# A change to a kernel

A Trainium2 kernel in raw Bass for eight cores. Each change is traced through the code before it is run; then its result is given, and at the end why.

## The reference

~~~python
import jax, jax.numpy as jnp
from jax import lax
import numpy as np
D_MODEL = 2048
BATCH = 16
SEQ = 2048
DEPTH = 2
WIDTH_POOL = D_MODEL // 4
WIDTH_CONV = (3 * D_MODEL) // 8
WIDTH_SGU = D_MODEL - WIDTH_POOL - WIDTH_CONV
POOL_WINDOWS = (2, 4, 8, 16)
N_POOL_GROUPS = len(POOL_WINDOWS)
POOL_GROUP_DIM = WIDTH_POOL // N_POOL_GROUPS
CONV_WIDTH = 31
N_SGU_HEADS = 6
SGU_HEAD_DIM = WIDTH_SGU // N_SGU_HEADS
CHUNK = 128
D_FF = 4 * D_MODEL
IN_WIDTH = WIDTH_POOL + 2 * WIDTH_CONV + 2 * WIDTH_SGU
N_MOD = 6
LN_EPS = 1e-5
ALPHA = (2.0 * DEPTH) ** 0.25
BETA = (8.0 * DEPTH) ** -0.25
MOD_INIT = 0.5
kernel_name = 'hybrid_pool_conv_sgu_deepnorm_block'
def _layer_norm(x, g, b):
    xf = x.astype(jnp.float32)
    mu = jnp.mean(xf, axis=-1, keepdims=True)
    var = jnp.mean(jnp.square(xf - mu), axis=-1, keepdims=True)
    y = (xf - mu) * lax.rsqrt(var + LN_EPS)
    return (y * g.astype(jnp.float32) + b.astype(jnp.float32)).astype(x.dtype)
def _causal_mean_minus_self(a, window):
    S = a.shape[1]
    af = a.astype(jnp.float32)
    cs = jnp.cumsum(af, axis=1)
    lagged = jnp.pad(cs, ((0, 0), (window, 0), (0, 0)))[:, :S]
    count = jnp.minimum(jnp.arange(1, S + 1, dtype=jnp.float32), float(window))
    mean = (cs - lagged) / count[None, :, None]
    return (mean - af).astype(a.dtype)
def _pool_mixer(a, w_grp, ls):
    B, S, _ = a.shape
    a = a.reshape(B, S, N_POOL_GROUPS, POOL_GROUP_DIM)
    pooled = jnp.stack([_causal_mean_minus_self(a[:, :, g], w) for g, w in enumerate(POOL_WINDOWS)], axis=2)
    y = jnp.einsum('bsgc,gcd->bsgd', pooled, w_grp)
    return y.reshape(B, S, WIDTH_POOL) * ls
def _conv_module(val, gate, conv_w, conv_b, ln_g, ln_b):
    h = val * jax.nn.sigmoid(gate)
    h = lax.conv_general_dilated(
        h, conv_w[:, None, :].astype(h.dtype), window_strides=(1,),
        padding=[(CONV_WIDTH - 1, 0)],
        dimension_numbers=('NWC', 'WIO', 'NWC'),
        feature_group_count=WIDTH_CONV) + conv_b
    h = _layer_norm(h, ln_g, ln_b)
    return jax.nn.silu(h)
def _sgu(z, w_s, b_s, ln_g, ln_b):
    z = jax.nn.gelu(z, approximate=False)
    u, v = jnp.split(z, 2, axis=-1)
    v = _layer_norm(v, ln_g, ln_b)
    B, S, _ = v.shape
    n_chunks = S // CHUNK
    v = v.reshape(B, n_chunks, CHUNK, N_SGU_HEADS, SGU_HEAD_DIM)
    mask = jnp.tril(jnp.ones((CHUNK, CHUNK), dtype=w_s.dtype))
    v = jnp.einsum('hts,bnshd->bnthd', w_s * mask, v) + b_s.T[:, :, None]
    return u * v.reshape(B, S, WIDTH_SGU)
def setup_inputs(seed: int = 0) -> dict:
    key = jax.random.key(seed)
    ks = jax.random.split(key, 24)
    f32 = jnp.float32
    nrm = lambda k, shape, s: jax.random.normal(k, shape, f32) * s
    L, D = DEPTH, D_MODEL
    return {
        'x': nrm(ks[0], (BATCH, SEQ, D), 1.0),
        'c': nrm(ks[1], (BATCH, D), 1.0),
        'w_mod': nrm(ks[2], (L, D, N_MOD * D), MOD_INIT * D ** -0.5),
        'b_mod': nrm(ks[3], (L, N_MOD * D), 0.02),
        'w_in': nrm(ks[4], (L, D, IN_WIDTH), D ** -0.5),
        'w_pool': nrm(ks[5], (L, N_POOL_GROUPS, POOL_GROUP_DIM, POOL_GROUP_DIM), POOL_GROUP_DIM ** -0.5),
        'ls_pool': 1.0 + nrm(ks[6], (L, WIDTH_POOL), 0.02),
        'conv_w': nrm(ks[7], (L, CONV_WIDTH, WIDTH_CONV), CONV_WIDTH ** -0.5),
        'conv_b': nrm(ks[8], (L, WIDTH_CONV), 0.02),
        'ln_conv_g': 1.0 + nrm(ks[9], (L, WIDTH_CONV), 0.02),
        'ln_conv_b': nrm(ks[10], (L, WIDTH_CONV), 0.02),
        'w_sgu': nrm(ks[11], (L, N_SGU_HEADS, CHUNK, CHUNK), CHUNK ** -0.5),
        'b_sgu': 1.0 + nrm(ks[12], (L, N_SGU_HEADS, CHUNK), 0.02),
        'ln_sgu_g': 1.0 + nrm(ks[13], (L, WIDTH_SGU), 0.02),
        'ln_sgu_b': nrm(ks[14], (L, WIDTH_SGU), 0.02),
        'w_out': nrm(ks[15], (L, D, D), BETA * D ** -0.5),
        'ln_mix_g': 1.0 + nrm(ks[16], (L, D), 0.02),
        'ln_mix_b': nrm(ks[17], (L, D), 0.02),
        'w_ff1': nrm(ks[18], (L, D, D_FF), D ** -0.5),
        'w_ff2': nrm(ks[19], (L, D_FF, D), BETA * D_FF ** -0.5),
        'ln_ff_g': 1.0 + nrm(ks[20], (L, D), 0.02),
        'ln_ff_b': nrm(ks[21], (L, D), 0.02),
    }
def reference(x, c, w_mod, b_mod, w_in, w_pool, ls_pool, conv_w, conv_b, ln_conv_g, ln_conv_b,
              w_sgu, b_sgu, ln_sgu_g, ln_sgu_b, w_out, ln_mix_g, ln_mix_b,
              w_ff1, w_ff2, ln_ff_g, ln_ff_b):
    c_act = jax.nn.silu(c)
    split_at = [WIDTH_POOL, WIDTH_POOL + WIDTH_CONV, WIDTH_POOL + 2 * WIDTH_CONV]
    for l in range(DEPTH):
        mod = c_act @ w_mod[l] + b_mod[l]
        sh_m, sc_m, g_m, sh_f, sc_f, g_f = [m[:, None, :] for m in jnp.split(mod, N_MOD, axis=-1)]
        h = x * (1.0 + sc_m) + sh_m
        p = h @ w_in[l]
        a, val, gate, z = jnp.split(p, split_at, axis=-1)
        y_pool = _pool_mixer(a, w_pool[l], ls_pool[l])
        y_conv = _conv_module(val, gate, conv_w[l], conv_b[l], ln_conv_g[l], ln_conv_b[l])
        y_sgu = _sgu(z, w_sgu[l], b_sgu[l], ln_sgu_g[l], ln_sgu_b[l])
        y = jnp.concatenate([y_pool, y_conv, y_sgu], axis=-1) @ w_out[l]
        x = _layer_norm(ALPHA * x + g_m * y, ln_mix_g[l], ln_mix_b[l])
        h = x * (1.0 + sc_f) + sh_f
        f = jnp.square(jax.nn.relu(h @ w_ff1[l])) @ w_ff2[l]
        x = _layer_norm(ALPHA * x + g_f * f, ln_ff_g[l], ln_ff_b[l])
    return x
~~~

## The kernel

This version passes the check below. Parts that the changes do not touch are left out, as marked.

~~~python
import numpy as np
import concourse.bass as bass
import concourse.mybir as mybir
from concourse.bass_utils import run_bass_kernel_spmd
from contextlib import ExitStack
F32 = mybir.dt.float32
BF16 = mybir.dt.bfloat16
U8 = mybir.dt.uint8
I32 = mybir.dt.int32
F32R = mybir.dt.float32r
AF = mybir.ActivationFunctionType
ALU = mybir.AluOpType
D = 2048
KC = 16
T = 512
L_ALL = 2
# ... lines 17 to 19 left out
CE = 2560
KE = 2048
NCV = 12
# ... lines 23 to 30 left out
U_A, U_GV, U_ZU, U_OUT, U_F1, U_F2 = 0, 2, 8, 11, 19, 51
NU = 83
# ... lines 33 to 42 left out
class Region:
    _all = {}
    def __init__(self, space, lo, hi, name=""):
        self.space, self.lo, self.hi, self.name = space, lo, hi, name
# ... lines 47 to 50 left out
        Region._all.setdefault(space, []).append(self)
    def overlaps(self):
        lst = Region._all[self.space]
        if self._ver != len(lst):
            self._ov = [o for o in lst if o.lo < self.hi and self.lo < o.hi]
# ... lines 56 to 61 left out
class K:
    def __init__(self, nc, es):
        self.nc, self.es = nc, es
        self.dry = False
        self.eng = {}
        for name, h in (("pe", nc.tensor), ("act", nc.scalar), ("dve", nc.vector),
                        ("pool", nc.gpsimd), ("sp", nc.sync)):
            self.eng[name] = Eng(h, self.newsem("e_" + name), is_pe=(name == "pe"))
    def newsem(self, name):
        return Sem(self.es.enter_context(self.nc.semaphore(name)))
    def _waits(self, E, reads, writes):
        deps = {}
        def add(tk):
            s, v = tk
            if deps.get(s, 0) < v:
# ... lines 77 to 87 left out
        for s, v in deps.items():
            if s is E.sem and E.is_pe:
                continue
            if E.known.get(s, 0) >= v:
# ... lines 92 to 94 left out
    def op(self, eng, fn, reads=(), writes=(), inc=True):
        if self.dry:
# ... lines 97 to 101 left out
        if inc:
            ins.then_inc(E.sem.h, 1)
            E.sem.count += 1
        for R in reads:
            if R.r.get(E.sem, 0) < v:
# ... lines 107 to 111 left out
    def dma(self, q, out, in_, reads, writes, sem, **kw):
        if self.dry:
            return None
        E = self.eng[q]
        self._waits(E, reads, writes)
        ins = E.h.dma_start(out=out, in_=in_, **kw)
        ins.then_inc(sem.h, 16)
        sem.count += 16
        for R in reads:
            R.r[sem] = sem.count
        for R in writes:
            R.w = (sem, sem.count)
            R.r = {}
        return ins
    def wait_final(self, s):
        if not self.dry:
            self.nc.scalar.wait_ge(s.h, s.count)
class Buf:
    def __init__(self, arena_ap, lo, nbytes, name):
        self.a, self.lo, self.nbytes, self.name = arena_ap, lo, nbytes, name
        self.reg = Region("sb", lo, lo + nbytes, name)
        self._subs = {}
    def v(self, dt, lo=0, n=None):
        esz = 4 if dt in (F32, I32, F32R) else (2 if dt == BF16 else 1)
        if n is None:
            n = (self.nbytes - lo) // esz
        return self.a[:, self.lo + lo:self.lo + lo + n * esz].bitcast(dt)
    def sub(self, lo, nbytes):
        key = (lo, nbytes)
        if key not in self._subs:
            self._subs[key] = Region("sb", self.lo + lo, self.lo + lo + nbytes, f"{self.name}[{lo}]")
        return self._subs[key]
class Bg:
    def __init__(self, items, s0, s1):
        self.items, self.s0, self.s1, self.done = items, s0, s1, 0
    def pump(self, i):
        want = len(self.items) * (i + 1 - self.s0) / float(self.s1 - self.s0)
        while self.done < len(self.items) and self.done < want:
            self.items[self.done]()
            self.done += 1
    def flush(self):
        while self.done < len(self.items):
            self.items[self.done]()
            self.done += 1
def build_program(npair):
    nc = bass.Bass("TRN2", target_bir_lowering=False, dynamic_dma_scratch_size=4096)
    ntile = 2 * npair
    def dram(name, shape, dt, kind):
        return nc.dram_tensor(name, shape, dt, kind=kind).ap()
    x_d = dram("x", [ntile * 128, KC * T], F32, "ExternalInput")
    y_d = dram("y", [ntile * 128, KC * T], F32, "ExternalOutput")
    wsl_d = dram("wsl", [L_ALL * NU * 128, UE], F32, "ExternalInput")
    wz_d = dram("wz", [L_ALL * 3 * 128, ZE], F32, "ExternalInput")
    wcv_d = dram("wcv", [L_ALL * NCV * 128, CE], F32, "ExternalInput")
# ... lines 166 to 170 left out
    wb_d = dram("wb", [L_ALL * NU * 128, UE], BF16, "Internal")
    wzb_d = dram("wzb", [L_ALL * 3 * 128, ZE], BF16, "Internal")
    wcvb_d = dram("wcvb", [L_ALL * NCV * 128, CE], BF16, "Internal")
    xp_d = dram("xp", [ntile * 128, KC * T], F32, "Internal")
    hs_d = dram("hs", [12 * 128, T], BF16, "Internal")
# ... lines 176 to 178 left out
    with es:
        k = K(nc, es)
        ARENA = 225088
        arena = es.enter_context(nc.sbuf_tensor("arena", [128, ARENA], U8))[:, :]
# ... lines 183 to 192 left out
        def alloc(name, nbytes):
            lo = (cur[0] + 63) // 64 * 64
            cur[0] = lo + nbytes
            assert cur[0] <= ARENA, (name, cur[0])
            return Buf(arena, lo, nbytes, name)
        X = [alloc("xA", 32768), alloc("xB", 32768)]
        HT = [alloc("hA", 16384), alloc("hB", 16384)]
        USIZE = 71168
        U0 = (cur[0] + 63) // 64 * 64
        UB = alloc("u", USIZE)
        H1 = [Buf(arena, U0, 32768, "h1A"), Buf(arena, U0 + 32768, 32768, "h1B")]
        uo = [U0]
        def ualloc(name, nbytes):
            lo = (uo[0] + 63) // 64 * 64
            uo[0] = lo + nbytes
            assert uo[0] <= U0 + USIZE, (name, uo[0] - U0)
            return Buf(arena, lo, nbytes, name)
        Y = [ualloc("yA", 16384), ualloc("yB", 16384)]
        HG = [ualloc("hgA", 48 * HW * 2), ualloc("hgB", 48 * HW * 2)]
        VLN = [ualloc("vlnA", 4 * 768 * 2), ualloc("vlnB", 4 * 768 * 2)]
        VGR = [ualloc(f"vg{i}", 1024) for i in range(2)]
        AT = [ualloc("aA", 576 * 4), ualloc("aB", 576 * 4)]
        HP = [ualloc("hpA", 1024), ualloc("hpB", 1024)]
        CO = [ualloc("co0", 1024), ualloc("co1", 1024)]
        RG = alloc("ring", RING)
        ACC = [alloc("accA", 2048), alloc("accB", 2048)]
        ACQ = [alloc("acqA", 2048), alloc("acqB", 2048)]
        SQ = [alloc(f"sq{i}", 2048) for i in range(2)]
        FT = [alloc(f"ft{i}", 576 * 4) for i in range(2)]
        ONEF = alloc("onef", 512)
        ONEB = alloc("oneb", 256)
        WMT = alloc("wmt", 768 * 2)
        WPB = alloc("wpb", 512 * 2)
        CH = alloc("ch", 768 * 4)
# ... lines 227 to 232 stand in the diff
        HPP = Buf(arena, HP[0].lo, 2048, "hpp")
        assert VGR[1].lo == VGR[0].lo + 1024 and HP[1].lo == HP[0].lo + 1024
        AHALO = alloc("ahalo", 2 * 64 * 4)
        HHALO = alloc("hhalo", 2 * 48 * 4 * 2)
        SMALL = [alloc(f"small{i}", 128) for i in range(8)]
        SM2 = alloc("sm2", 64)
        C2 = alloc("c2", 128)
        C2B = alloc("c2b", 64)
        BMD = alloc("bmd", NGC * 4)
        CST = alloc("cst", 16)
        ppo = {}
        o = 0
        for nm, n in PPN:
            ppo[nm] = (o, n)
            o += L_ALL * n
        def ppv(nm, l, i0=0, n=1):
            o, per = ppo[nm]
            a = o + l * per + i0
            return PP.v(F32)[:, a:a + n]
        csem = k.newsem("csem")
        NRS = 8
# ... lines 254 to 259 stand in the diff
        hwsem = [k.newsem(f"hw{i}") for i in range(2)]
        hrsem = [k.newsem(f"hr{i}") for i in range(12)]
        cwsem = [k.newsem(f"cw{i}") for i in range(2)]
        crsem = [k.newsem(f"cr{i}") for i in range(12)]
        cst = CST.v(F32)
        onef, oneb = ONEF.v(F32), ONEB.v(BF16)
        xT = [b_.v(F32).rearrange("p (k t) -> p k t", t=T) for b_ in X]
        hT = [b_.v(BF16).rearrange("p (k t) -> p k t", t=T) for b_ in HT]
        yT = [b_.v(BF16).rearrange("p (k t) -> p k t", t=T) for b_ in Y]
        h1T = [b_.v(BF16).rearrange("p (k t) -> p k t", t=T) for b_ in H1]
        UV = arena[:, U0:U0 + USIZE].bitcast(BF16)
        hg0 = HG[0].lo - U0
        assert HG[1].lo - HG[0].lo == 48 * HW * 2
        hg = UV[:, hg0 // 2:hg0 // 2 + 2 * 48 * HW].rearrange("p (b g t) -> p b g t", b=2, t=HW)
        vln = [b_.v(BF16).rearrange("p (b f) -> p b f", f=768) for b_ in VLN]
        aT = [b_.v(F32) for b_ in AT]
        ft = [b_.v(F32) for b_ in FT]
        a8s = [v.rearrange("q (p s) -> q p s", s=72) for v in aT]
        f8s = [v.rearrange("q (p s) -> q p s", s=72) for v in ft]
        sq = [b_.v(F32) for b_ in SQ]
        acc, acq = [b_.v(F32) for b_ in ACC], [b_.v(F32) for b_ in ACQ]
        wmt = WMT.v(BF16).rearrange("p (a t) -> p a t", t=128)
        wpb = WPB.v(BF16).rearrange("p (a t) -> p a t", t=128)
# ... lines 283 to 293 left out
        def yr(b, kc):
            return Y[b].sub(kc * 1024, 1024)
        def h1r(b, j):
            return H1[b].sub(j * 1024, 1024)
        def hgr(b, c):
            return HG[b].sub(c * 8 * HW * 2, 8 * HW * 2)
        SHM, S1M, GMA, SHF, S1F, GFA = range(6)
        def dsc(m, l, kc, b):
            a = ((l * 6 + m) * 16 + kc) * 2 + b
            return der[:, a:a + 1]
        def derr(m, l, kc):
            return DER.sub((l * 6 + m) * 128 + kc // 2 * 16, 16)
        dreg = {}
        def dr(kind, g):
            if (kind, g) not in dreg:
                n = len(dreg)
                dreg[(kind, g)] = Region("dram", n, n + 1, f"{kind}{g}")
            return dreg[(kind, g)]
        order = []
        fetched = {}
        ring = {}
        usz = {"w": UE * 2, "z": ZE * 2, "c": CE * 2, "m": UE * 2, "k": KE * 4}
# ... lines 316 to 325 stand in the diff
            while ring["issued"] < len(order):
                kind, g = order[ring["issued"]]
                n = usz[kind]
                spots = [s_ * SLOT for s_ in range(RING // SLOT) if all(a != s_ * SLOT for _, a in ring["live"])]
                if not spots:
                    return
                lo = min(spots, key=lambda a: ring["last"].get(a, -1))
                ring["last"][lo] = ring["issued"]
                i = ring["issued"]
                key = (lo, n)
                if key not in ring["bufs"]:
                    ring["bufs"][key] = Buf(arena, RG.lo + lo, n, f"w{lo}_{n}")
                buf = ring["bufs"][key]
                rows = slice(g * 128, (g + 1) * 128)
                s = i % NRS
                if kind == "m":
                    k.dma("pool", buf.v(BF16), wmod_d[rows, :], [], [buf.reg], ringsw[s], max_dma_last_dim=8192)
                elif kind == "k":
                    k.dma("sp", buf.v(F32), wk_d[rows, :], [], [buf.reg], ringsem[s])
                else:
# ... lines 346 to 352 stand in the diff
                            ring["st"][i] = (b_d[rows, :], kind, g, s)
                    else:
                        k.dma("sp", buf.v(BF16), b_d[rows, :], [dr(kind, g)], [buf.reg], ringsem[s])
                ring["live"].append((i, lo))
                ring["bufs"][i] = buf
                ring["issued"] += 1
        def w_get(kind, g):
            if k.dry:
                order.append((kind, g))
                return None
            i = ring["taken"]
            assert order[i] == (kind, g), (order[i], kind, g)
            ring_fill()
            assert ring["issued"] > i
            ring["taken"] += 1
            buf = ring["bufs"].pop(i)
            if i in ring["st"]:
                out, kind_, g_, s = ring["st"].pop(i)
                k.dma("sp", out, buf.v(BF16), [buf.reg], [dr(kind_, g_)], stsem[s])
            return i, buf
        def w_free(w):
            if k.dry:
                return
            ring["live"] = [e for e in ring["live"] if e[0] != w[0]]
            ring_fill()
        def precast(kind, g):
            w = w_get(kind, g)
            w_free(w)
        def mm16(wv, e0, wreg, rhs, rregs, bank, bankr, ks=range(KC)):
            n = len(ks)
            for i, kc in enumerate(ks):
                k.op("pe", lambda kc=kc, i=i: nc.tensor.matmul(
                    bank, lhsT=wv[:, e0 + kc * 128:e0 + kc * 128 + 128], rhs=rhs(kc), start=(i == 0),
                    stop=(i == n - 1)), [wreg, rregs(kc)], [bankr], inc=(i == n - 1))
        nop = lambda: None
        def setup():
            for buf, src in ((C2, c2_d), (BMD, bmod_d), (PP, pp_d)):
                k.dma("sp", buf.v(F32), src, [], [buf.reg], csem)
# ... lines 391 to 405 left out
        def setup2():
            k.op("pool", lambda: nc.gpsimd.iota(IOTA.v(I32, 0, 16), pattern=[[1, 8], [8, 2]], base=1,
                                                channel_multiplier=0), [], [IOTA.reg])
            k.op("dve", lambda: nc.vector.tensor_copy(out=IOTF.v(F32, 0, 16), in_=IOTA.v(I32, 0, 16)),
                 [IOTA.reg], [IOTF.reg])
            for g in range(4):
                k.op("dve", lambda g=g: nc.vector.tensor_scalar(
                    out=invc[:, g * 16:(g + 1) * 16], in0=IOTF.v(F32, 0, 16), scalar1=float(2 << g), scalar2=None,
                    op0=ALU.min), [IOTF.reg, INVC.reg], [INVC.reg])
            k.op("dve", lambda: nc.vector.reciprocal(out=invc, in_=invc), [INVC.reg], [INVC.reg])
        def layer_consts(l):
            w = w_get("k", l)
            if k.dry:
# ... lines 419 to 423 left out
            k.op("pool", lambda: nc.gpsimd.iota(IOTA.v(I32), pattern=[[1, 8], [8, 16]], base=0,
                                                channel_multiplier=0), [], [IOTA.reg])
            k.op("dve", lambda: nc.vector.tensor_copy(out=IOTF.v(F32), in_=IOTA.v(I32)), [IOTA.reg], [IOTF.reg])
            k.op("dve", lambda: nc.vector.scalar_tensor_tensor(
                out=wsm.rearrange("p (a t) -> p a t", t=128),
                in0=IOTF.v(F32).unsqueeze(1).to_broadcast([128, 6, 128]), scalar=PP.v(F32)[:, ROWI:ROWI + 1],
                in1=wsm.rearrange("p (a t) -> p a t", t=128), op0=ALU.is_ge, op1=ALU.mult),
                [IOTF.reg, PP.reg, r], [r])
# ... lines 432 to 443 left out
            w_free(w)
        def mod_unit(u):
            w = w_get("m", u)
            if k.dry:
                return
            wv = w[1].v(BF16)
            bank, bankr = nextbank()
            for c in range(2):
                for kc in range(KC):
                    e0 = (c * 16 + kc) * 128
                    k.op("pe", lambda c=c, kc=kc, e0=e0: nc.tensor.matmul(
                        bank[:, c * 2:c * 2 + 2], lhsT=wv[:, e0:e0 + 128], rhs=c2b[:, kc, :], start=(kc == 0),
                        stop=(kc == KC - 1)), [w[1].reg, C2B.reg], [bankr], inc=(kc == KC - 1))
            w_free(w)
# ... lines 458 to 467 left out
        def xsrc(ph, b, q):
            if ph[0] == "M" and ph[1] == 0:
                return x_d, []
            return xp_d, [dr("xp", (b * npair + ph[2]) * 4 + q)]
        def x_load(ph, b, q):
            r0 = (b * npair + ph[2]) * 128
            src, rr = xsrc(ph, b, q)
            k.dma("sp", X[b].v(F32, q * 8192, 2048), src[r0:r0 + 128, q * 2048:(q + 1) * 2048],
                  rr, [xr(b, q * 4 + j) for j in range(4)], x0sem[b * 4 + q])
        def x_park(ph, b, q):
            r0 = (b * npair + ph[2]) * 128
            last = ph[0] == "F" and ph[1] == L_ALL - 1
            k.dma("act", (y_d if last else xp_d)[r0:r0 + 128, q * 2048:(q + 1) * 2048], X[b].v(F32, q * 8192, 2048),
                  [xr(b, q * 4 + j) for j in range(4)],
                  [dr("y" if last else "xp", (b * npair + ph[2]) * 4 + q)], psem[b * 4 + q])
# ... lines 483 to 494 left out
        def hstream_items(ph):
            seq = [(b, kc) for b in range(2) for kc in range(KC)]
            msc, msh = (S1M, SHM) if ph[0] == "M" else (S1F, SHF)
            def ld(i):
                b, kc = seq[i]
                r0 = (b * npair + ph[2]) * 128
                src, rr = xsrc(ph, b, kc // 4)
                k.dma("sp", ft[i % 2][:, 0:T], src[r0:r0 + 128, kc * T:(kc + 1) * T],
# ... lines 503 to 529 left out
        def main_ln_items(b, l, gname, bname, after):
# ... lines 531 to 542 left out
            for kc in range(KC):
                items.append(lambda kc=kc: (norm(kc), aff(kc)))
                if after[kc] is not None:
                    items.append(after[kc])
# ... lines 547 to 549 left out
        def pend_items(i, b):
            kind, l, p = phases[i]
            after = [None] * KC
            for q in range(4):
                after[q * 4 + 3] = lambda q=q: x_park(phases[i], b, q)
            g, be = ("lnmg", "lnmb") if kind == "M" else ("lnfg", "lnfb")
            return main_ln_items(b, l, g, be, after)
        def resid(b, l, gm, oc, bank, bankr, i, stat):
# ... lines 558 to 566 left out
            k.op("act", lambda: nc.scalar.activation(out=sq[i], in_=xT[b][:, oc, :], func=AF.Square),
                 [xr(b, oc)], [SQ[i].reg])
            p0, r0 = (xT[b][:, 0, :], xr(b, 0)) if oc == 1 else (acc[b], ACC[b].reg)
            k.op("pool", lambda: nc.gpsimd.tensor_tensor(out=acc[b], in0=p0, in1=xT[b][:, oc, :], op=ALU.add),
                 [r0, xr(b, oc)], [ACC[b].reg])
            k.op("pool", lambda: nc.gpsimd.tensor_tensor(out=acq[b], in0=acq[b], in1=sq[i], op=ALU.add),
                 [ACQ[b].reg, SQ[i].reg], [ACQ[b].reg])
        def phase(pi_):
            kind, l, p = phases[pi_]
            first = p == 0
            prev = phases[pi_ - 1] if pi_ else None
            nxt = phases[pi_ + 1] if pi_ + 1 < len(phases) else None
            ticks, att, bgs = [], {}, []
            def at(t, fn):
                att.setdefault(t, []).append(fn)
            hold = {}
            def shared(key, kind, g, begin, end, body):
                if begin:
                    hold[key] = w_get(kind, g)
                if k.dry:
                    return
                w = hold[key]
                body(w)
                if end:
                    w_free(w)
            def in_chunk(b, unit, half, evict, begin, end):
                def body(w):
                    bank, bankr = nextbank()
                    mm16(w[1].v(BF16), half * 2048, w[1].reg, lambda kc: hT[b][:, kc, :],
                         lambda kc: hr(b, kc), bank, bankr)
                    evict(bank, bankr)
                shared("in", "w", l * NU + unit, begin, end, body)
            def ev_gate(b, c):
                def f(bank, bankr):
                    k.op("act", lambda: nc.scalar.activation(out=ft[b][:, 0:T], in_=bank, func=AF.Sigmoid),
                         [bankr], [FT[b].reg])
                return f
            def ev_val(b, c):
                def f(bank, bankr):
# ... lines 606 to 616 stand in the diff
                      hs_d[r0:r0 + 128, :].rearrange("q (g s) -> q g s", s=64),
                      [dr("hs", b * 6 + c)], [hgr(b, c)], hrsem[b * 6 + c])
            def hg_halo():
                for b in range(2):
                    rr = [hgr(b, c) for c in range(6)]
                    if first:
                        k.op("pool", lambda: nc.gpsimd.memset(hg[:, b, :, 0:HALO:4], 0.0), [], rr)
                    else:
                        k.op("pool", lambda: nc.gpsimd.tensor_copy(out=hg[:, b, :, 0:HALO:4], in_=hhalo[:, b]),
                             [HHALO.sub(b * 384, 384)], rr)
            def hg_fill(b, c):
                g = slice(c * 8, c * 8 + 8)
                k.op("dve", lambda: nc.vector.tensor_copy(
                    out=hg[:, b, g, 0:16].rearrange("q g (j t) -> q g j t", t=4)[:, :, :, 1:4],
                    in_=hg[:, b, g, HW - 16:HW].rearrange("q g (j t) -> q g j t", t=4)[:, :, :, 0:3]),
                    [hgr(b, c)], [hgr(b, c)])
            def hg_save():
# ... lines 634 to 645 stand in the diff
                    for d in range(5):
                        e0 = (gi * 5 + d) * 128
# ... lines 648 to 661 stand in the diff
                k.dma("sp", yT[b][:, 4 + c, :].rearrange("q (p s) -> q p s", s=64),
                      cs_d[c * 128:(c + 1) * 128, :].rearrange(
                          "(p c) (g b s) -> (c g) p b s", p=8, g=8, b=2)[:, :, b, :],
                      [dr("cs", 2 * c), dr("cs", 2 * c + 1)], [yr(b, 4 + c)], crsem[b * 6 + c])
            def csb(b, c):
                o = (SQ, AT)[b][c % 2]
                return o.v(BF16, (c // 2 % 2) * 1024, 512), o.sub((c // 2 % 2) * 1024, 1024)
            def csq(b, c):
                v, vr = csb(b, c)
                k.op("act", lambda: nc.scalar.activation(out=v, in_=yT[b][:, 4 + c, :], func=AF.Square),
                     [yr(b, 4 + c)], [vr])
            def cstats(b, c):
                v, vr = csb(b, c)
                k.op("pe", lambda: nc.tensor.matmul(banks[SUMB], lhsT=oneb, rhs=yT[b][:, 4 + c, :],
                                                   start=(c == 0), stop=(c == 5)),
                     [ONEB.reg, yr(b, 4 + c)], [bank_r[SUMB]], inc=(c == 5))
                k.op("pe", lambda: nc.tensor.matmul(banks[SQB], lhsT=oneb, rhs=v, start=(c == 0), stop=(c == 5)),
                     [ONEB.reg, vr], [bank_r[SQB]], inc=True)
            def cnb(b, c):
                if b == 0:
                    return [ACC[0], ACQ[0], ACC[1], ACQ[1], SQ[0], SQ[1]][c]
                return [ACC[1], ACQ[1], AT[0], AT[1], VGP, HPP][c]
            def conv_ln_items(b):
                items = ln_stats_items(b, 768.0, 0, False)
                def nrm(c):
                    o = cnb(b, c)
                    ov = o.v(F32, 0, T)
                    k.op("dve", lambda: nc.vector.scalar_tensor_tensor(
                        out=ov, in0=banks[SUMB], scalar=-1.0 / 768.0, in1=yT[b][:, 4 + c, :],
                        op0=ALU.mult, op1=ALU.add), [yr(b, 4 + c), bank_r[SUMB]], [o.reg])
                    k.op("dve", lambda: nc.vector.tensor_tensor(out=ov, in0=banks[SQB], in1=ov, op=ALU.mult),
                         [o.reg, bank_r[SQB]], [o.reg])
                return items + [lambda c=c: nrm(c) for c in range(6)]
# ... lines 695 to 751 left out
            def pmm(b, g):
                if k.dry:
# ... lines 754 to 760 left out
            def vgs(b, tb, i):
                if i == 0:
                    return Y[b].v(F32, 10240 + tb * 1024, 256), Y[b].sub(10240 + tb * 1024, 1024)
# ... lines 764 to 766 left out
            def zv(b, tb, i):
                def body(w):
                    wv = w[1].v(BF16)
                    bank, bankr = nextbank()
                    for kc in range(KC):
                        k.op("pe", lambda kc=kc: nc.tensor.matmul(
                            bank[:, 0:256], lhsT=hT[b][:, kc, tb:T:4],
                            rhs=wv[:, kc * 256:(kc + 1) * 256], start=(kc == 0), stop=(kc == KC - 1)),
                            [w[1].reg, hr(b, kc)], [bankr], inc=(kc == KC - 1))
# ... lines 776 to 811 left out
            def sgu(b, h):
                if k.dry:
                    return
                bank, bankr = nextbank()
                for tb in range(4):
                    k.op("pe", lambda tb=tb: nc.tensor.matmul(
                        bank[:, tb * 128:(tb + 1) * 128], lhsT=vln[b][:, tb, h * 128:(h + 1) * 128],
                        rhs=wmt[:, h, :], start=True, stop=True),
                        [VLN[b].sub(tb * 1536, 1536), WMT.reg], [bankr], inc=(tb == 3))
# ... lines 821 to 830 left out
            def out_chunk(b, oc, begin, end):
# ... lines 832 to 836 left out
                shared("out", "w", l * NU + U_OUT + oc // 2, begin, end, body)
            def ff1(b, j, begin, end):
                def body(w):
                    bank, bankr = nextbank()
                    mm16(w[1].v(BF16), (j % 2) * 2048, w[1].reg, lambda kc: hT[b][:, kc, :],
                         lambda kc: hr(b, kc), bank, bankr)
                    f = st["f"] % 2
                    st["f"] += 1
                    k.op("act", lambda: nc.scalar.activation(out=ft[f][:, 0:T], in_=bank, func=AF.Square),
                         [bankr], [FT[f].reg])
                    k.op("dve", lambda: nc.vector.scalar_tensor_tensor(
                        out=h1T[b][:, j % 32, :], in0=bank, scalar=0.0, in1=ft[f][:, 0:T], op0=ALU.is_gt,
                        op1=ALU.mult), [bankr, FT[f].reg], [h1r(b, j % 32)])
                shared("ff", "w", l * NU + U_F1 + j // 2, begin, end, body)
            def ff2(b, oc, half, begin, end):
                def body(w):
                    bank, bankr = nextbank()
                    mm16(w[1].v(BF16), 0, w[1].reg, lambda j: h1T[b][:, j, :], lambda j: h1r(b, j),
                         bank, bankr, range(32))
                    resid(b, l, GFA, oc, bank, bankr, b, half == 1)
                shared("ff", "w", l * NU + U_F2 + oc * 2 + half, begin, end, body)
            if kind == "M":
                for c in range(6):
                    for half, ev in ((0, ev_gate), (1, ev_val)):
                        for b in range(2):
# ... lines 862 to 873 stand in the diff
                        ticks.append(lambda b=b, g=g: in_chunk(
                            b, U_A + g // 2, g % 2, ev_a(b, g), g % 2 == 0 and b == 0, g % 2 == 1 and b == 1))
                        at(32 + 2 * g + b, lambda b=b, g=g: pmm(b, g))
                for i in range(3):
                    for tb in range(4):
                        for b in range(2):
                            ticks.append(lambda b=b, tb=tb, i=i: zv(b, tb, i))
                            if i == 2:
                                at(49 + 2 * tb + b, lambda b=b, tb=tb: zfin(b, tb))
                for h in range(0, 6, 2):
                    for b in range(2):
                        for h_ in (h, h + 1):
                            ticks.append(lambda b=b, h=h_: in_chunk(
# ... lines 887 to 901 stand in the diff
                            ticks.append(lambda b=b, oc=oc: out_chunk(b, oc, oc % 2 == 0, oc % 2 == 1))
                    bgs.append(Bg(ln_mix_items(0, l), 84, 99))
                else:
                    for oc in range(KC):
                        for b in range(2):
                            ticks.append(lambda b=b, oc=oc: out_chunk(
# ... lines 908 to 914 stand in the diff
                own = prev == ("M", l, p)
                if own:
                    bgs.append(Bg(ln_mix_items(1, l), 0, 14))
                    for j in range(16):
                        ticks.append(lambda j=j: ff1(0, j, j % 2 == 0, j % 2 == 1))
                for j in range(16 if own else 0, 32):
                    for b in range(2):
                        ticks.append(lambda b=b, j=j: ff1(
                            b, j, j % 2 == 0 and b == 0, j % 2 == 1 and b == 1))
                if own:
                    for j in range(16):
                        ticks.append(lambda j=j: ff1(1, j, j % 2 == 0, j % 2 == 1))
                assert len(ticks) == 64
                for oc in range(KC):
                    for b in range(2):
                        ticks.append(lambda b=b, oc=oc: ff2(b, oc, 0, b == 0, b == 1))
                for j in range(32, 64):
                    for b in range(2):
                        ticks.append(lambda b=b, j=j: ff1(
                            b, j, j % 2 == 0 and b == 0, j % 2 == 1 and b == 1))
                assert len(ticks) == 160
                if nxt is None:
                    for b in range(2):
                        for oc in range(KC):
                            ticks.append(lambda b=b, oc=oc: ff2(b, oc, 1, True, True))
                    bgs.append(Bg(pend_items(pi_, 0), 176, 190))
                else:
                    for oc in range(KC):
                        for b in range(2):
                            ticks.append(lambda b=b, oc=oc: ff2(b, oc, 1, b == 0, b == 1))
                    bgs.append(Bg(hstream_items(nxt), 160, 190))
# ... lines 946 to 952 stand in the diff
                at(20, lambda: layer_consts(0))
            if phases[pi_] == ("M", 0, 1):
                bgs.append(Bg(mod_items(range(24, 40)), 24, 82))
            if kind == "F" and l == 0:
                nf = [q for q in phases if q[0] == "F" and q[1] == 0]
                fi = nf.index(phases[pi_])
                if fi == 0:
                    bgs.append(Bg(mod_items(range(40, 48)), 16, 60))
                if fi == 1:
                    bgs.append(Bg(mod_items(range(48, 72) if npair > 2 else range(48, 96)), 20, 158))
                if fi == 2:
                    bgs.append(Bg(mod_items(range(72, 96)), 20, 158))
                if fi == npair - 1:
                    bgs.append(Bg([lambda g=g: precast("w", NU + g) for g in range(U_F1)]
                                  + [lambda g=g: precast("z", 3 + g) for g in range(3)]
                                  + [lambda g=g: precast("c", NCV + g) for g in range(NCV)], 20, 158))
                    at(159, lambda: layer_consts(1))
            for t, f in enumerate(ticks):
                f()
                for a in att.get(t, ()):
                    a()
                for b_ in bgs:
                    if t >= b_.s0:
                        b_.pump(t)
            for b_ in bgs:
                b_.flush()
            assert not att or max(att) < len(ticks)
        order0 = [("M", 0, 0), ("M", 0, 1), ("F", 0, 1), ("F", 0, 0)]
        for p in range(2, npair):
            order0 += [("M", 0, p), ("F", 0, p)]
        phases = list(order0)
        for p in range(npair):
            phases += [("M", 1, p), ("F", 1, p)]
        def program():
# ... lines 987 to 999 left out
            for it in pend_items(len(phases) - 1, 1):
# ... lines 1001 to 1003 left out
        for dry in (True, False):
            k.dry = dry
# ... lines 1006 to 1013 left out
def _units_for_layer(w_in, conv_w, w_out, w_ff1, w_ff2):
    u = np.zeros((NU, 128, UE), np.float32)
# ... lines 1016 to 1023 left out
    for j in range(64):
        u[U_F1 + j // 2][:, (j % 2) * 2048:(j % 2 + 1) * 2048] = _chunk_a(w_ff1, j * 128)
# ... lines 1026 to 1031 left out
    cv = np.zeros((NCV, 8, 16, 4, 5, 8, 16), np.float32)
    taps = conv_w.reshape(31, 6, 16, 2, 4)
    ci = np.arange(16)
    for d in range(5):
        for pi in range(8):
            for po in range(8):
                lag = 8 * d + po - pi
                if 0 <= lag <= 30:
                    t = taps[30 - lag].transpose(0, 2, 3, 1).reshape(NCV, 4, 16)
                    for c in range(16):
                        cv[:, pi, c, :, d, po, c] = t[:, :, c]
    return u, z, cv.reshape(NCV, 128, CE)
def _prep_shared(inp):
# ... lines 1045 to 1047 left out
    wsl = np.concatenate([u for u, _, _ in uz], axis=0).reshape(L_ALL * NU * 128, UE)
    wz = np.concatenate([z for _, z, _ in uz], axis=0).reshape(L_ALL * 3 * 128, ZE)
    wcv = np.concatenate([c for _, _, c in uz], axis=0).reshape(L_ALL * NCV * 128, CE)
# ... lines 1051 to 1075 left out
def _maps(inputs, ncores):
# ... lines 1077 to 1079 left out
    for r in range(ncores):
# ... lines 1081 to 1083 left out
        maps.append(m)
# ... lines 1085 to 1092 left out
~~~

## The check

Each version is built for the chip and then run in the instruction-level simulator with its race detector on. The run must end, and the outputs must be finite and agree with the reference within bounds. A version can fail by a data race, a semaphore race, a deadlock, NaN or inf, wrong values, a read of memory that it has not written, or a refusal by the build. The simulator fills memory that was never written with NaN and refuses most reads of bytes that still belong to an earlier tile.

## Change 1, to the kernel above

~~~diff
--- before.py
+++ after.py
@@ -227,6 +227,8 @@
         PP = alloc("pp", NPP * 4)
         DER = alloc("der", 6 * L_ALL * 32 * 4)
         INVC = alloc("invc", 256)
+        CW = [Buf(arena, Y[i].lo + 10240, CE * 2, f"cw{i}") for i in range(2)]
+        cstore = {}
         IOTA = Buf(arena, CO[0].lo, 512, "iota")
         IOTF = Buf(arena, CO[1].lo, 512, "iotf")
         VGP = Buf(arena, VGR[0].lo, 2048, "vgp")
@@ -254,6 +256,9 @@
         ringsem = [k.newsem(f"ring{i}") for i in range(NRS)]
         ringsw = [k.newsem(f"ringsw{i}") for i in range(NRS)]
         stsem = [k.newsem(f"wst{i}") for i in range(NRS)]
+        cvsem = [k.newsem(f"cv{i}") for i in range(2)]
+        cvsw = [k.newsem(f"cvsw{i}") for i in range(2)]
+        cvst = [k.newsem(f"cvst{i}") for i in range(2)]
         x0sem = [k.newsem(f"x0s{i}") for i in range(8)]
         xsem = [k.newsem(f"xs{i}") for i in range(2)]
         psem = [k.newsem(f"ps{i}") for i in range(8)]
@@ -316,10 +321,10 @@
         def ring_reset():
             ring.update(issued=0, taken=0, live=[], bufs={}, last={}, st={})
             fetched.clear()
-        def late_store(kind, g):
+        def need_of(kind, g):
             if kind == "c":
-                return g < NCV
-            return kind == "w" and U_F1 <= g % NU < U_F1 + 8
+                return int(g < NCV)
+            return int(kind == "w" and U_F1 <= g % NU < U_F1 + 8)
         def ring_fill():
             if k.dry:
                 return
@@ -346,7 +351,7 @@
                     f_d, b_d = {"w": (wsl_d, wb_d), "z": (wz_d, wzb_d), "c": (wcv_d, wcvb_d)}[kind]
                     cnt = fetched.get((kind, g), 0)
                     fetched[(kind, g)] = cnt + 1
-                    need = 1 if late_store(kind, g) else 0
+                    need = need_of(kind, g)
                     if cnt <= need:
                         k.dma("pool", buf.v(BF16), f_d[rows, :], [], [buf.reg], ringsw[s], max_dma_last_dim=8192)
                         if cnt == need:
@@ -606,11 +611,12 @@
                     k.op("dve", lambda: nc.vector.tensor_tensor(
                         out=HP[b].v(BF16), in0=bank, in1=ft[b][:, 0:T], op=ALU.mult),
                         [bankr, FT[b].reg], [HP[b].reg])
-                    r0 = (b * 6 + c) * 128
-                    k.dma("sp", hs_d[r0:r0 + 128, :].rearrange("(p c) (g s) -> (c g) p s", p=8, g=8),
-                          HP[b].v(BF16).rearrange("q (p s) -> q p s", s=64),
-                          [HP[b].reg], [dr("hs", b * 6 + c)], hwsem[b])
                 return f
+            def hs_store(b, c):
+                r0 = (b * 6 + c) * 128
+                k.dma("sp", hs_d[r0:r0 + 128, :].rearrange("(p c) (g s) -> (c g) p s", p=8, g=8),
+                      HP[b].v(BF16).rearrange("q (p s) -> q p s", s=64),
+                      [HP[b].reg], [dr("hs", b * 6 + c)], hwsem[b])
             def hg_load(b, c):
                 r0 = (b * 6 + c) * 128
                 k.dma("sp", hg[:, b, c * 8:c * 8 + 8, HALO:HW],
@@ -634,12 +640,28 @@
                 for b in range(2):
                     k.op("pool", lambda: nc.gpsimd.tensor_copy(out=hhalo[:, b], in_=hg[:, b, :, HW - 13:HW:4]),
                          [hgr(b, c) for c in range(6)], [HHALO.sub(b * 384, 384)])
+            def conv_fetch(u):
+                g = l * NCV + u
+                cnt = fetched.get(("c", g), 0)
+                fetched[("c", g)] = cnt + 1
+                if k.dry:
+                    return
+                buf, i = CW[u % 2], u % 2
+                rows = slice(g * 128, (g + 1) * 128)
+                if cnt <= need_of("c", g):
+                    k.dma("pool", buf.v(BF16), wcv_d[rows, :], [], [buf.reg], cvsw[i], max_dma_last_dim=8192)
+                else:
+                    k.dma("sp", buf.v(BF16), wcvb_d[rows, :], [dr("c", g)], [buf.reg], cvsem[i])
+                cstore[u] = cnt == need_of("c", g)
             def conv(u):
-                w = w_get("c", l * NCV + u)
                 if k.dry:
                     return
                 c = u // 2
-                wv = w[1].v(BF16)
+                cw = CW[u % 2]
+                wv = cw.v(BF16)
+                if cstore[u]:
+                    g = l * NCV + u
+                    k.dma("sp", wcvb_d[g * 128:(g + 1) * 128, :], wv, [cw.reg], [dr("c", g)], cvst[u % 2])
                 bank, bankr = nextbank()
                 for gi in range(4):
                     g = u * 4 + gi
@@ -648,14 +670,15 @@
                         k.op("pe", lambda gi=gi, g=g, d=d, e0=e0: nc.tensor.matmul(
                             bank[:, gi * 128:(gi + 1) * 128], lhsT=wv[:, e0:e0 + 128],
                             rhs=hg[:, :, g, HALO - 4 * d:HW - 4 * d], start=(d == 0), stop=(d == 4)),
-                            [w[1].reg, hgr(0, c), hgr(1, c)], [bankr], inc=(gi == 3 and d == 4))
-                w_free(w)
+                            [cw.reg, hgr(0, c), hgr(1, c)], [bankr], inc=(gi == 3 and d == 4))
                 i = u % 2
                 k.op("dve", lambda: nc.vector.tensor_tensor(
                     out=CO[i].v(BF16).rearrange("q (g t) -> q g t", t=128),
                     in0=bank.rearrange("q (g t) -> q g t", t=128),
                     in1=ppv("cb", l, u * 4, 4).unsqueeze(2).to_broadcast([128, 4, 128]), op=ALU.add),
                     [bankr, PP.reg], [CO[i].reg])
+            def cs_store(u):
+                c, i = u // 2, u % 2
                 k.dma("sp", cs_d[c * 128:(c + 1) * 128, i * 512:(i + 1) * 512], CO[i].v(BF16),
                       [CO[i].reg], [dr("cs", u)], cwsem[i])
             def yc_load(b, c):
@@ -862,12 +885,16 @@
                             ticks.append(lambda b=b, c=c, half=half, ev=ev: in_chunk(
                                 b, U_GV + c, half, ev(b, c), half == 0 and b == 0, half == 1 and b == 1))
                     for b in range(2):
-                        at(4 * c + 5, lambda b=b, c=c: hg_load(b, c))
+                        at(4 * c + 3 + b, lambda b=b, c=c: hs_store(b, c))
+                        at(4 * c + 6, lambda b=b, c=c: hg_load(b, c))
                         at(4 * c + 9, lambda b=b, c=c: hg_fill(b, c))
-                    at(4 * c + 10, lambda c=c: conv(2 * c))
-                    at(4 * c + 12, lambda c=c: conv(2 * c + 1))
+                    for j in range(2):
+                        at(4 * c + 10 + 2 * j, lambda c=c, j=j: conv(2 * c + j))
+                        at(4 * c + 11 + 2 * j, lambda c=c, j=j: cs_store(2 * c + j))
                     for b in range(2):
                         at(4 * c + 14, lambda b=b, c=c: yc_load(b, c))
+                for u in range(NCV):
+                    at(max(u + 1, 2 * u + 6), lambda u=u: conv_fetch(u))
                 at(33, hg_save)
                 for g in range(4):
                     for b in range(2):
@@ -887,15 +914,15 @@
                                 b, U_ZU + h // 2, h % 2, ev_zu(b, h), h % 2 == 0 and b == 0, h % 2 == 1 and b == 1))
                             at(min(67, len(ticks)), lambda b=b, h=h_: sgu(b, h))
                 for c in range(6):
-                    at(34 + c, lambda c=c: csq(0, c))
-                    at(36 + c, lambda c=c: cstats(0, c))
-                    at(50 + c, lambda c=c: csq(1, c))
-                    at(52 + c, lambda c=c: cstats(1, c))
+                    at(35 + c, lambda c=c: csq(0, c))
+                    at(38 + c, lambda c=c: cstats(0, c))
+                    at(52 + c, lambda c=c: csq(1, c))
+                    at(54 + c, lambda c=c: cstats(1, c))
                 at(57, lambda: conv_act(0))
                 at(67, lambda: conv_act(1))
                 assert len(ticks) == 68
-                bgs.append(Bg(conv_ln_items(0), 42, 49))
-                bgs.append(Bg(conv_ln_items(1), 58, 66))
+                bgs.append(Bg(conv_ln_items(0), 44, 51))
+                bgs.append(Bg(conv_ln_items(1), 60, 67))
                 if nxt == ("F", l, p):
                     for b in range(2):
                         for oc in range(KC):
@@ -908,7 +935,7 @@
                                 b, oc, oc % 2 == 0 and b == 0, oc % 2 == 1 and b == 1))
                     bgs.append(Bg(hstream_items(nxt), 69, 98))
                 assert len(ticks) == 100
-                xl = (36, 60)
+                xl = (30, 60)
                 own = pi_ == 0
                 hg_halo()
             else:
@@ -946,7 +973,7 @@
                 assert len(ticks) == 192
                 xl = (44, 60)
             if not own:
-                bgs.append(Bg(pend_items(pi_ - 1, 0) + pend_items(pi_ - 1, 1), 0, 31 if kind == "M" else 40))
+                bgs.append(Bg(pend_items(pi_ - 1, 0) + pend_items(pi_ - 1, 1), 0, 34 if kind == "M" else 40))
                 bgs.append(Bg([lambda b=b, q=q: x_load(phases[pi_], b, q) for b in range(2) for q in range(4)], *xl))
             if phases[pi_] == ("M", 0, 0):
                 bgs.append(Bg(mod_items(range(16, 24)), 22, 64))
~~~

### Trace

1. The hunks, in order.
 - New `CW[i]` of `CE * 2` = 5120 bytes at `Y[i].lo + 10240`, plus `cstore`.
 - New semaphores `cvsem`, `cvsw`, `cvst`, two each.
 - `late_store` becomes `need_of`, and `ring_fill` uses it.
 - The `hs` DMA moves out of `ev_val` into `hs_store`.
 - `conv` takes its weights from `CW` through `conv_fetch`, not from the ring. The DMA of `CO` moves into `cs_store`.
 - Ticks are assigned to `hs_store`, `hg_load`, `cs_store` and `conv_fetch`.
 - `csq`, `cstats` and `conv_ln_items` move a little later.
 - `xl` becomes (30, 60) in M, and the pending LN in M runs over 0 to 34.

2. Do the `CW` bytes hold live Y data? 10240 to 15360 is rows 10 to 14 of Y. `yc_load` writes rows 4 to 9. `vgs(b, tb, 0)` uses `Y[b]` from 10240. M ticks are 24 gate/val, 8 `a` (24..31), 24 `zv` (32..55) and 12 `zu` (56..67). `conv(u)` runs at 2u+10, so `conv(10)` reads `CW[0]` at 30 and `conv(11)` reads `CW[1]` at 32. The body of tick 32 is `zv(0,0,0)`, which touches `Y[0]`. `zv(1,0,0)` on `Y[1]` comes at 33, after `conv(11)`. The printed users do not collide. The `a` helpers in 695 to 751 are left out.

3. Does `conv_fetch` overwrite weights still needed? It runs at `max(u + 1, 2 * u + 6)` = 2u+6: u=0 at 6, u=5 at 16, u=11 at 28. The earlier user of the same buffer is `conv(u-2)`, also at 2u+6. It was registered first, in the `for c` loop, so the reads are emitted before the refill. The DMA has `[buf.reg]` as its write, so it waits for those reads. Closed.

4. Can waits on `cvsw`, `cvsem` or `cvst` be met by another DMA's increments? Fetch u+2 waits for PE's `conv(u)`, which waited for fetch u. A store is recorded as a read of `cw.reg`, so the next fetch waits for the full `cvst` count, and the next store waits for that fetch. At most one DMA per semaphore is in flight. This meets the Trainium skill's DMA page, which wants one semaphore per in-flight slot and a wait for the full increment.

5. Fetch counts. Layer 0 has `need_of` = 1. M(0,0) sees cnt 0 and casts; M(0,1) sees cnt 1, casts and stores; M(0,2) sees cnt 2 and reads `wcvb_d`. For layer 1, `precast("c", NCV + g)` raises the count in the ring and stores, so M(1,0) sees cnt 1 > 0 and reads. `conv_fetch` also counts in the dry pass. `ring_reset` clears `fetched`, but its call sites are left out, so no verdict rests there.

6. `hs_store`: `ev_val(b,c)` writes `HP[b]` at 4c+2+b, the store is at 4c+3+b, and the next write of `HP[b]` is at 4c+6+b. For c=0, b=1 that is 3, 4, 7. `hg_load(b,0)` is at 6, after both stores, then fill at 9 and `conv(0)` at 10. For c=5: stores at 23 and 24, load 26, fill 29, convs 30 and 32, and `hg_save` 33. Closed.

7. `cs_store`: `conv(u)` writes `CO[u%2]` at 2u+10, the store reads it at 2u+11, and the next `conv` on that buffer is at 2u+14. `yc_load` for c is at 4c+14, after `cs_store(2c+1)` at 4c+13. Among convolutions the lifetime closes. The data in CO now stays live from one tick to the next, however. Does anything else write CO in that gap?

8. CO has aliases: `IOTA = Buf(arena, CO[0].lo, 512, "iota")` and `IOTF = Buf(arena, CO[1].lo, 512, "iotf")`. `layer_consts` writes both: an iota into `IOTA.v(I32)`, then `tensor_copy(out=IOTF.v(F32), in_=IOTA.v(I32))`, all 128 floats, 512 bytes. Its call for layer 0 is `at(20, lambda: layer_consts(0))`, and the printed kernel shows it directly under `if phases[pi_] == ("M", 0, 0):` and its `bgs.append`.

9. Tick 20 in M(0,0). `conv(5)` has c=2, j=1, so it runs at 4*2+10+2 = 20 and writes all 1024 bytes of `CO[1]`. `layer_consts(0)` was registered for tick 20 later than `conv(5)`, so `for a in att.get(t, ())` runs it afterwards. `cs_store(5)` is at 4*2+11+2 = 21. The emission order is: `conv(5)` writes `CO[1]`, `layer_consts` writes bytes 0 to 511 of `CO[1]`, `cs_store(5)` reads `CO[1]`. In the old code the `cs` DMA was inside `conv(5)`, so it was emitted before the `tensor_copy` into `IOTF`, which then had to wait for it.

10. Would region tracking prevent this? It makes the damage orderly: the IOTF copy waits behind the conv write, and `cs_store(5)` waits for the latest overlapping writer. That is no race, but the DMA takes the iota bytes. `CO[0]` escapes: `conv(4)` is at 18 and its store at 19, and `conv(6)` at 22 comes after `layer_consts`.

11. Size of the effect. The first 512 bytes of `CO[1]` are 256 bf16 values per partition, the gi = 0 and 1 blocks of unit 5, on all 128 partitions. With `t=128` as (b, 16 steps) they cover both b. They become the halves of fp32 0.0 to 127.0: the low half is zero, and the high half is a finite bf16 up to 127. `yc_load(b,2)` brings them into row 6 of both Y tiles. The squares enter the LN sums over 768 channels and inflate the variance for affected tokens, so every conv channel of those tokens changes. `out_chunk` carries that into x for pair 0 of layer 0 and then to the output. All values are finite, and no unwritten byte is read.

12. Remaining places.
 - `csq(0,4)` at 39 reuses SQ[0]'s first half after `cstats(0,0)` at 38. `csq(1,4)` at 56 follows `cstats(1,0)` at 54.
 - `cstats(0,5)` is at 43, LN 0 runs 44 to 50, and `cstats(1,0)` is at 54. `cstats(1,5)` is at 59, LN 1 runs 60 to 66, and `conv_act(1)` is at 67. Closed.
 - The pending LN ends at 33, before `csq` at 35. `x_load(0,0)` at 30 follows the b=0 parks, which are in the first half of the list. The b=1 loads start at 45.
 - About eighty named semaphores are printed, below the 256 on the core, of which some are reserved. `CW` takes no new space.

13. One fault is found, fixed by emission order on every run: `layer_consts(0)` overwrites half of `CO[1]` between `conv(5)` and `cs_store(5)`. The waits order these accesses, so neither a race nor a hang precedes it, and the data is finite. The forecast is wrong values. The hidden call sites of `ring_reset` are the only remaining doubt about which failure comes first.

Verdict before the run: it gives wrong values (chance of passing: 4 in 100).

### Result

The version gave wrong values.

~~~text
output 0 (16, 2048, 2048): relative error 2.646e-02 (under 2e-2 is asked for); farthest at (6, 420, 1228): 2.324103355407715 for 1.0837196111679077
~~~

## Trying a fix

Steps 9 to 11 found this: finite data at 2.646e-02 against 2e-2. Token 420 at (6, 420, 1228) falls in a first 512-token tile, likely pair 0. `layer_consts(0)` must follow `cs_store(5)` and precede `conv(6)`; tick 21 supplies both, with `CO` kept shared.

~~~diff
--- before.py
+++ after.py
@@ -978,5 +978,5 @@
             if phases[pi_] == ("M", 0, 0):
                 bgs.append(Bg(mod_items(range(16, 24)), 22, 64))
-                at(20, lambda: layer_consts(0))
+                at(21, lambda: layer_consts(0))
             if phases[pi_] == ("M", 0, 1):
                 bgs.append(Bg(mod_items(range(24, 40)), 24, 82))
~~~

At tick 21 `cs_store(5)` is registered first, so the iota writes wait for its read of `CO[1]`; `CO[0]` was stored at 19 and `conv(6)` comes at 22. The ring order is rebuilt by the dry pass, and `mod_items` begins only at 22. `pmm` and `sgu` come at 32 and later. `layer_consts(1)` at 159 meets no convolution. A second wrong value hidden behind the first is the main remaining risk. Chance of passing: 90 in 100.

The patched version passed the check.

The run confirms that tick 21 lies clear of the stored results; the patched version was not run on a chip. It cures the fault and keeps every line of the change. Two wordings need correction. "must follow `cs_store(5)`" is too strong: tick 19, after `cs_store(4)`, also lies between a store and the next `conv`. "the iota writes wait" misnames the writer: the iota writes the first half of `CO[0]`, and the `tensor_copy` writes the first half of `CO[1]`. Lines 419 to 423 and 432 to 443 of `layer_consts` are left out, so that tick 21 suits its other accesses rests on the run.

## Why change 1 failed

The rule that decides the case comes from the code: a later read takes what the last emitted writer of the bytes left, and tracked waits keep that order whatever it is. A chip would store the same wrong bytes, since the fault is in the emitted order. Before the change the DMA stood inside `conv`, so it was emitted ahead of the constants, and their write had to wait for it.

The trace in hindsight. Steps 8 and 9 decided it. One detail in step 11 is false: "as (b, 16 steps)". The 128 columns are 2 values of b times 64 steps, as `"(p c) (g b s) -> (c g) p b s"` with `b=2` and 1024 columns of 8 groups shows; the reach over both b stands. Steps 2 and 5 left the hidden `a` helpers and the call sites of `ring_reset` open; step 13 is too narrow in calling the second the only remaining doubt. The patched version keeps `CW` and `conv_fetch` and passes, which settles both doubts as far as the check sees.

To carry over. When a change splits a buffer's write from its read across ticks, list every alias of those bytes and every callback emitted in the gap, one-off ones such as `layer_consts` included; tracked waits order an overwrite but do not stop it.
